# A change to a kernel

A Trainium2 kernel in Tile. Each change is traced through the code before it is run; then its result is given, and at the end why.

## The inputs

From the reference program:

~~~python
D_MODEL = 1024
BATCH = 1
SEQ = 512
DEPTH = 1
MIX_WIDTH = D_MODEL
DIFF_WIDTH = MIX_WIDTH // 2
MLA_WIDTH = MIX_WIDTH - DIFF_WIDTH
DIFF_HEADS = 4
DIFF_HEAD_DIM = DIFF_WIDTH // DIFF_HEADS // 2
DIFF_V_DIM = 2 * DIFF_HEAD_DIM
MLA_HEADS = 4
MLA_V_DIM = MLA_WIDTH // MLA_HEADS
MLA_NOPE_DIM = 128
MLA_ROPE_DIM = 64
MLA_QK_DIM = MLA_NOPE_DIM + MLA_ROPE_DIM
MLA_Q_RANK = 256
MLA_KV_RANK = 128
ROPE_THETA = 10000.0
DIFF_Q_COLS = DIFF_HEADS * 2 * DIFF_HEAD_DIM
DIFF_K_COLS = DIFF_HEADS * 2 * DIFF_HEAD_DIM
DIFF_V_COLS = DIFF_HEADS * DIFF_V_DIM
IN_SPLITS = (DIFF_Q_COLS, DIFF_K_COLS, DIFF_V_COLS, MLA_Q_RANK, MLA_KV_RANK, MLA_ROPE_DIM)
IN_WIDTH = sum(IN_SPLITS)
IN_OFFSETS = tuple(int(o) for o in np.cumsum(IN_SPLITS)[:-1])
N_EXPERTS = 32
TOP_K = 4
D_FF_EXPERT = D_MODEL
SWIGLU_LIMIT = 7.0
SWIGLU_ALPHA = 1.702
MOE_BLOCK = 128
Q_BLOCK = 128
LN_EPS = 1e-5
SUBLN_EPS = 1e-5
MLA_RMS_EPS = 1e-6
DN_ALPHA = (2.0 * DEPTH) ** 0.25
def setup_inputs(seed: int = 0) -> dict:
    key = jax.random.key(seed)
    ks = jax.random.split(key, 24)
    f32 = jnp.float32
    L, D, E, F = DEPTH, D_MODEL, N_EXPERTS, D_FF_EXPERT
    def nrm(k, shape, scale):
        return jax.random.normal(k, shape, f32) * scale
    return {
        "x": nrm(ks[0], (BATCH, SEQ, D), 1.0),
        "positions": jnp.broadcast_to(jnp.arange(SEQ, dtype=jnp.int32), (BATCH, SEQ)),
        "w_in": nrm(ks[1], (L, D, IN_WIDTH), D ** -0.5),
        "lambda_q1": nrm(ks[2], (L, DIFF_HEAD_DIM), 0.1),
        "lambda_k1": nrm(ks[3], (L, DIFF_HEAD_DIM), 0.1),
        "lambda_q2": nrm(ks[4], (L, DIFF_HEAD_DIM), 0.1),
        "lambda_k2": nrm(ks[5], (L, DIFF_HEAD_DIM), 0.1),
        "subln_g": 1.0 + nrm(ks[6], (L, DIFF_V_DIM), 0.02),
        "mla_q_norm_g": 1.0 + nrm(ks[7], (L, MLA_Q_RANK), 0.02),
        "w_uq": nrm(ks[8], (L, MLA_Q_RANK, MLA_HEADS * MLA_QK_DIM), MLA_Q_RANK ** -0.5),
        "mla_kv_norm_g": 1.0 + nrm(ks[9], (L, MLA_KV_RANK), 0.02),
        "w_ukv": nrm(ks[10], (L, MLA_KV_RANK, MLA_HEADS * (MLA_NOPE_DIM + MLA_V_DIM)), MLA_KV_RANK ** -0.5),
        "w_o": nrm(ks[11], (L, MIX_WIDTH, D), MIX_WIDTH ** -0.5 * DN_BETA),
        "ln1_g": 1.0 + nrm(ks[12], (L, D), 0.02),
        "ln1_b": nrm(ks[13], (L, D), 0.02),
        "w_router": nrm(ks[14], (L, D, E), D ** -0.5),
        "b_router": nrm(ks[15], (L, E), 0.01),
        "w_gate_up": nrm(ks[16], (L, E, D, 2 * F), D ** -0.5),
        "b_gate_up": nrm(ks[17], (L, E, 2 * F), 0.01),
        "w_down": nrm(ks[18], (L, E, F, D), F ** -0.5 * DN_BETA),
        "b_down": nrm(ks[19], (L, E, D), 0.01),
        "ln2_g": 1.0 + nrm(ks[20], (L, D), 0.02),
        "ln2_b": nrm(ks[21], (L, D), 0.02),
    }
def setup_inputs(seed=0):
    import zlib
    import numpy as np
    out = dict(_drawn_inputs(seed))
    spreads = {}
    factors = {'lambda_k2': 4.123,
     'subln_g': 15.747,
     'mla_q_norm_g': 8.0,
     'mla_kv_norm_g': 8.0,
     'b_router': 4.527,
     'b_gate_up': 8.0,
     'b_down': 8.0,
     'ln2_g': 8.728,
     'ln2_b': 8.118}
    for name, (base, spread) in spreads.items():
        noise = np.random.default_rng([zlib.crc32(name.encode()), seed]).standard_normal(out[name].shape)
        drawn = base * np.exp(spread * noise) if base else spread * noise
        out[name] = __import__('jax').numpy.asarray(drawn.astype(out[name].dtype))
    for name, factor in factors.items():
        out[name] = (out[name] * factor).astype(out[name].dtype)
    return out
~~~

## The kernel

This version passes the check below. Parts that the changes do not touch are left out, as marked.

~~~python
import math
from contextlib import ExitStack
import numpy as np
import concourse.bass as bass
import concourse.tile as tile
from concourse import mybir
F32 = mybir.dt.float32
F32R = mybir.dt.float32r
BF = mybir.dt.bfloat16
I32 = mybir.dt.int32
U32 = mybir.dt.uint32
AF = mybir.ActivationFunctionType
ALU = mybir.AluOpType
AX = mybir.AxisListType
PSUM = bass.MemoryType.PSUM
DRAM = bass.MemoryType.DRAM
P = 128
S = 512
D = 1024
NT = S // P
KD = D // P
E = 32
FF = 1024
TOPK = 4
# ... lines 25 to 28 left out
SUBLN_EPS = 1e-5
SW = 1.702
LIM = 7.0
# ... lines 32 to 47 stand in the diff
def _two_pi_parts():
    parts, rest = [], 2.0 * math.pi
    for _ in range(4):
        e = math.floor(math.log2(rest)) - 5
        c = math.floor(rest / 2.0 ** e) * 2.0 ** e
        parts.append(c)
# ... lines 54 to 56 left out
def constants():
    c = np.zeros((P, C_END), np.float32)
    def put(name, v):
        a, b = _cols[name]
        c[:len(v), a:b] = v
# ... lines 62 to 66 left out
    put("pc", np.where(p[:, None] // E == np.arange(NT)[None, :], p[:, None] % E, -1))
    put("pm", np.where(p[:, None] // (2 * E) == np.arange(2)[None, :], p[:, None] % E, -1))
    put("iota1", np.broadcast_to(p + 1.0, (P, P)))
    put("ut", p[:, None] < p[None, :])
    tok = p[:, None] + P * np.arange(NT)[None, :]
    v1, v2 = S - tok, TOPK * (S - tok)
    put("rh", np.stack([v1 // 128 * 128, v1 % 128, v2 // 256 * 256, v2 % 256 + 1], -1).reshape(P, 16))
# ... lines 74 to 105 stand in the diff
        while self.nc <= min(i, len(self.src) - 1):
            for _ in self.pieces(4 if self.nc == 0 else self.kn.parts):
                pass
        self.ahead()
    def pieces(self, pieces, in_ring=False):
        kn, i = self.kn, self.nc
# ... lines 112 to 123 stand in the diff
        self.at += 1
        self.conv_to(i + la)
# ... lines 126 to 131 stand in the diff
        self.la_conv, self.parts = 2, 1
        self.loop = True
    def tap(self, name, t):
# ... lines 135 to 142 left out
        self.slots[j] = pool.tile([P, 2048], dt, name=f"raw{j}", tag=f"raw{j}")
        return self.slots[j]
    def release(self, *tiles):
        for t in tiles:
            j, = [j for j, s in self.slots.items() if s is t]
            del self.slots[j]
            self.free.append(j)
    def release_all(self):
        self.slots, self.free = {}, list(range(self.nslots))
    def convert(self, t, a, n, in_ring):
        nc = self.nc
        if in_ring:
            self.limit = NRAW
            hi, lo = self.in_ring = self.raw_slot(F32R), self.raw_slot(F32R)
        else:
            hi = self.hp.tile([P, 2048], F32R, name="whi", tag="whi")
            lo = self.hp.tile([P, 2048], F32R, name="wlo", tag="wlo")
        w = a * n
        def step(j, pieces):
            js = slice(w * j // pieces, w * (j + 1) // pieces)
            nc.scalar.copy(hi[:, js], t[:, js])
            nc.vector.tensor_tensor(lo[:, js], t[:, js], hi[:, js].bitcast(F32), op=ALU.subtract)
        return (hi[:, :w].rearrange("p (a n) -> p a n", a=a), lo[:, :w].rearrange("p (a n) -> p a n", a=a)), step
    def mm3(self, out, l, r, start, stop):
        nc = self.nc
        nc.tensor.matmul(out, l[0], r[0], start=start, stop=False)
        nc.tensor.matmul(out, l[0], r[1], start=False, stop=False)
        nc.tensor.matmul(out, l[1], r[0], start=False, stop=stop)
    def split(self, dst, src, scale=None):
# ... lines 172 to 185 left out
    def tp(self, shape=(P, 512), dt=F32):
        return self.pt.tile(list(shape), dt, name="tp", tag="tp")
# ... lines 188 to 191 left out
        s2 = self.sin[:, t, None, 32:].to_broadcast([P, n, 32])
        b = self.work.tile([P, 512], F32, name="rope_b", tag="rope_b", bufs=1)
        bv = b[:, :n * 64].rearrange("p (n d) -> p n d", d=64)
        nc.vector.tensor_tensor(dst, src, c, op=ALU.mult)
# ... lines 196 to 198 left out
    def bcast(self, ap, n, off=0):
        return bass.AP(tensor=ap.tensor, offset=ap.offset + off, ap=[[0, P], [1, n]])
    def percol(self, ap, n):
        return bass.AP(tensor=ap.tensor, offset=ap.offset, ap=[[1, P], [P, n]])
    def setup(self, ctx):
        nc, tc, i = self.nc, self.tc, self.i
        self.cp = ctx.enter_context(tc.tile_pool(name="const", bufs=1))
        self.sm = ctx.enter_context(tc.tile_pool(name="small", bufs=2))
        self.hp = ctx.enter_context(tc.tile_pool(name="hilo", bufs=3))
        self.ring = ctx.enter_context(tc.tile_pool(name="ring", bufs=1))
        self.nslots = NRAW
        self.release_all()
        self.limit = 6
        self.dp = ctx.enter_context(tc.tile_pool(name="dram", bufs=1, space=DRAM))
        self.x1d = self.dp.tile([S, D], F32, name="x1d")
        self.yd = self.dp.tile([S * TOPK, D], F32, name="yd")
        self.st = Stream(self)
        w_in = i["w_in"][0]
        for c0, c1 in ((1536, 1984), (512, 1024), (0, 512), (1024, 1536)):
            for h in range(2):
                self.st.add(w_in[h * 512:(h + 1) * 512, c0:c1].rearrange("(a p) n -> p a n", p=P), 4, c1 - c0)
            if c0 == 512:
                self.st.add(i["w_uq"][0].rearrange("(a p) n -> p a n", p=P), 2, 768)
                self.st.add(i["w_ukv"][0].rearrange("(a p) n -> p a n", p=P), 1, 1024)
        w_o = i["w_o"][0]
# ... lines 224 to 235 stand in the diff
        tmp = self.tmp = self.hp.tile([P, 2048], F32, name="tmp", tag="wlo")
        nc.sync.dma_start(cst, i["consts"][:, :C_KEEP])
        nc.gpsimd.dma_start(tmp[:, :C_END - C_KEEP], i["consts"][:, C_KEEP:])
        self.c = {k: cst[:, a:b] if b <= C_KEEP else tmp[:, a - C_KEEP:b - C_KEEP] for k, (a, b) in _cols.items()}
        self.ident = self.c["ident"]
        self.pos_i = self.cp.tile([P, NT], I32, name="pos_i")
# ... lines 242 to 251 left out
    def sincos(self, wp):
        nc = self.nc
        pos = self.tmp[:, 904:904 + NT]
# ... lines 255 to 264 left out
        parts = _two_pi_parts()
# ... lines 266 to 318 left out
            xh = w.tile([P, KD, S], F32R, name="xh")
            xl = w.tile([P, KD, S], F32R, name="xl")
# ... lines 321 to 376 left out
            junk = w.tile([P, 256], BF, name="junk")
# ... lines 378 to 461 left out
    def attention(self):
        nc, tc, i = self.nc, self.tc, self.i
        with ExitStack() as cx:
# ... lines 465 to 513 left out
                    mx = self.sm.tile([P, 1], F32, name="mx", tag="mx", bufs=8)
# ... lines 515 to 553 left out
                        junk = w.tile([P, P], BF, name="junk", tag="junk")
# ... lines 555 to 639 left out
            def convert():
                while conv:
                    if next(conv[0], self) is not self:
                        return
                    conv.pop(0)
            done, started, ended, drain = [], [], 0, 0
# ... lines 646 to 648 left out
            for n, (unit, finished) in enumerate(PLAN):
# ... lines 650 to 667 left out
                if unit < 0:
# ... lines 669 to 671 left out
                    elif drain == 2:
# ... lines 673 to 703 left out
    def ln_apply(self, z, st, g, b):
        nc = self.nc
        mv, rs = st
        for n in range(2):
            ns = slice(n * 512, (n + 1) * 512)
# ... lines 709 to 715 left out
    def route_setup(self):
        nc = self.nc
        cp = self.cp
        self.utb = cp.tile([P, P], BF, name="utb")
        self.oneb = cp.tile([P, P], BF, name="oneb")
# ... lines 721 to 726 stand in the diff
        nc.gpsimd.tensor_copy(self.maskw[:, 384:], self.c["mask"])
        self.mhalf = cp.tile([P, 4], F32, name="mhalf")
        nc.gpsimd.memset(self.mhalf, -0.5)
        self.sel = cp.tile([P, NT, E], BF, name="sel")
        self.rk1 = cp.tile([P, NT, E], F32, name="rk1")
        self.gates = cp.tile([P, NT, TOPK], F32, name="gates")
        self.ixf = cp.tile([P, NT, TOPK], F32, name="ixf")
# ... lines 734 to 736 left out
    def route(self, q, ps, br):
        nc, sm = self.nc, self.sm
        lg = sm.tile([P, E], F32, name="lg", tag="lg")
        nc.vector.tensor_tensor(lg, ps[:, :E], br, op=ALU.add)
        mx = sm.tile([P, 8], F32, name="mx8", tag="mx8")
        ix = sm.tile([P, 8], U32, name="ix8", tag="ix8")
# ... lines 743 to 747 left out
            nc.vector.tensor_scalar(wk[:, k], self.c["iotae"], self.ixf[:, q, k:k + 1], float(k + 1),
                                    op0=ALU.is_equal, op1=ALU.mult)
# ... lines 750 to 753 left out
        self.top = mx
    def route2(self, q):
        nc, sm = self.nc, self.sm
        mx = self.top
        nm = sm.tile([P, 1], F32, name="nm", tag="nm")
        gs = sm.tile([P, 1], F32, name="gs", tag="gs")
# ... lines 760 to 768 left out
        ps = self.tp()
        before = sorted(range(NT), key=lambda t: ORDER.rindex(str(t)))
        before = before[:before.index(q)]
# ... lines 772 to 775 left out
    def build(self):
        nc, tc = self.nc, self.tc
        with ExitStack() as ctx:
# ... lines 779 to 787 left out
            self.me = ctx.enter_context(tc.tile_pool(name="me", bufs=1))
            self.xg = [self.me.tile([P, D], F32, name=f"xg{j}") for j in range(2)]
# ... lines 790 to 798 left out
    def moe(self, ctx):
        nc, tc, i = self.nc, self.tc, self.i
        mp = self.mp = ctx.enter_context(tc.tile_pool(name="moe", bufs=1))
        self.pa = ctx.enter_context(tc.tile_pool(name="pa", bufs=3, space=PSUM))
        self.pt = ctx.enter_context(tc.tile_pool(name="pt3", bufs=2, space=PSUM))
        self.biasr = mp.tile([P, 1536], F32R, name="biasr")
        self.v = mp.tile([P, E], F32, name="v")
        self.vi = mp.tile([1, E], I32, name="vi")
        self.oh = mp.tile([P, 2, E], F32, name="oh")
# ... lines 808 to 814 stand in the diff
        self.free.append(NRAW)
# ... lines 816 to 823 stand in the diff
                if b == 0 and k > 0:
                    next(perm, None)
                if b == 1 and k == 0:
                    for _ in perm:
                        pass
                    self.prep((2, 0))
# ... lines 830 to 886 stand in the diff
        if self.loop:
            self.overflow_loop()
        self.tap("yd", self.yd)
# ... lines 890 to 920 stand in the diff
        for t in range(NT):
            nc.vector.tensor_scalar(bd[:, t * E:(t + 1) * E], v, self.c["pc"][:, t:t + 1], None, op0=ALU.is_equal)
        yield
        ps = self.tp()
        for j in range(2):
            src = back if j == 1 else arrays[j].rearrange("p t e -> p (t e)")
            nc.tensor.transpose(ps[:, j * P:(j + 1) * P], src, self.ident)
# ... lines 928 to 930 left out
        ps = self.tp()
        for j in range(2):
            js = slice(j * P, (j + 1) * P)
# ... lines 934 to 937 left out
    def bias_load(self):
# ... lines 939 to 942 left out
        gu, dn = i["b_gate_up"][0], i["b_down"][0]
        self.braw = []
        for parts, tag in ((((0, gu[:, :FF]),), "s"), (((0, gu[:, FF:1536]), (1, gu[:, 1536:])), "u"),
                           (((1, dn),), "y")):
# ... lines 947 to 951 left out
    def bias_part(self, n):
# ... lines 953 to 955 left out
        for g, c, w in (((0, 0, 1024),), ((0, 1024, 512), (1, 0, 512)), ((1, 512, 1024),))[n]:
            rows, rest = slice(64 * g, 64 * g + 64), slice(64 * g + 32, 64 * g + 64)
            cs = slice(c, c + w)
            nc.scalar.copy(b[rows, cs], t[rows, :w])
            nc.gpsimd.tensor_tensor(b[rest, cs], t[rest, :w], b[rest, cs].bitcast(F32), op=ALU.subtract)
    def acc(self):
        return self.pa.tile([P, D], F32, name="acc", tag="acc")
    def prep(self, u):
        for t in range(NT):
            self.prep_tile(u, t)
    def prep_tile(self, u, t):
        nc = self.nc
        B = self.blk.setdefault(u, {})
# ... lines 969 to 978 stand in the diff
        for j in range(2):
            oh = B["oh"][j] if "oh" in B else self.oh[:, j, b:b + 1]
            B["sel"].append(self.mp.tile([P, P], F32R, name="selw", tag="selw", bufs=6))
            self.nc.vector.tensor_scalar(B["sel"][j], self.oneb, oh, None, op0=ALU.mult)
    def prep2(self, u):
        nc = self.nc
        B = self.blk[u]
        m = B["mk"] = B.pop("m")
        ps = self.tp()
        for t in range(NT):
            rh = B["rh"][:, t] if "rh" in B else self.rh[:, t, u[0]]
            nc.tensor.matmul(ps[:, :4], m[:, t], rh, start=t == 0, stop=t == NT - 1)
# ... lines 991 to 1009 stand in the diff
        gs = slice(4 * g, 4 * g + 4)
        hi, lo = dst[0][:, gs], dst[1][:, gs]
        tps = self.tp()
        for k in range(4):
            nc.tensor.transpose(tps[:, k * P:(k + 1) * P], src[:, k * P:(k + 1) * P], self.ident)
        v = tps.rearrange("p (k t) -> p k t", k=4)
        nc.scalar.activation(hi, v, AF.Copy, scale=1.0 if scale is None else scale)
        if scale is None:
            nc.vector.tensor_tensor(lo, v, hi.bitcast(F32), op=ALU.subtract)
        else:
            nc.vector.scalar_tensor_tensor(lo, v, scale, hi.bitcast(F32), op0=ALU.mult, op1=ALU.subtract)
# ... lines 1021 to 1181 stand in the diff
        for j in range(2):
            B["oh"].append(mp.tile([P, 1], F32, name="ohj", tag=f"ohj{j}"))
            nc.vector.tensor_scalar(B["oh"][j], self.c["pm"][:, j:j + 1], 0.0, oh[:, 2:3], op0=ALU.is_ge, op1=ALU.mult)
        self.ei = mp.tile([1, 1], I32, name="ei", tag="ei")
        nc.vector.tensor_copy(self.ei, oh[:1, 1:2])
        at = mp.tile([P, E], F32, name="oat", tag="oat")
        nc.vector.tensor_scalar(at, self.v, oh[:, 1:2], None, op0=ALU.is_equal)
        atb = at[:, None, :].to_broadcast([P, NT, E])
        tmp = mp.tile([P, NT, E], F32, name="otmp", tag="otmp")
        rk = B["rk"] = mp.tile([P, NT], F32, name="ork", tag="ork")
        nc.vector.tensor_tensor(tmp, self.rk1, atb, op=ALU.mult)
        self.reduce_add(rk, tmp)
        nc.vector.tensor_scalar(rk, rk, oh[:, 0:1], None, op0=ALU.subtract)
        rh = B["rh"] = mp.tile([P, NT, 4], BF, name="orh", tag="orh")
        nc.vector.tensor_copy(rh, self.c["rh"].rearrange("p (t c) -> p t c", t=NT))
        nc.vector.tensor_tensor(tmp, self.rh[:, :, :, 3], atb, op=ALU.mult)
        self.reduce_add(rh[:, :, 3], tmp)
# ... lines 1199 to 1201 left out
                                                  max_val=E - 1)
        return self.reg[b]
# ... lines 1204 to 1222 stand in the diff
        n = nc.values_load(self.nloop[:1, :1], min_val=0, max_val=NPAIR)
        keep = self.st
# ... lines 1225 to 1231 stand in the diff
            self.prep2(u)
            self.gather(u)
# ... lines 1234 to 1241 stand in the diff
            self.tail_again()
        self.st = keep
    def tail_gb(self, n):
        nc = self.nc
        if n == 0:
            gb = self.gb = self.spare(F32)
            self.lng2, self.lnb2 = gb[:, :D], gb[:, D:]
        ps = self.tp()
# ... lines 1250 to 1261 left out
        nc.vector.tensor_reduce(self.gw, gk, axis=AX.X, op=ALU.add)
# ... lines 1263 to 1275 left out
    def tail_more(self):
        yv = self.yd.rearrange("(t p k) d -> t p (k d)", p=P, k=TOPK)
        while len(self.ys) < 2 * NT and self.used < self.nslots:
            t, j = divmod(len(self.ys), 2)
            self.ys.append(self.raw_slot())
            self.nc.sync.dma_start(self.ys[-1], yv[t, :, j * 2 * D:(j + 1) * 2 * D])
    def tail(self, b):
        nc = self.nc
        B = self.blk[b, 0]
        one = self.one
        dg = self.dg
        mt = one[:, 1536:].rearrange("p (t s) -> p t s", t=NT)
        sm = self.sm
        mf = self.mp.tile([P, NT, P], F32, name="mf", tag="s")
        nc.gpsimd.tensor_copy(mf, B["mk"])
        ps = self.tp()
# ... lines 1292 to 1296 left out
        nc.vector.tensor_copy(tok[:, :1], B["idx"][:, 0:1])
        nc.vector.tensor_scalar(tok[:, :1], tok[:, :1], 1.0, None, op0=ALU.add)
        tok4 = sm.tile([P, NT], F32, name="tok4")
        nc.vector.tensor_scalar(tok4, self.c["kv"], -float(P), tok[:, :1], op0=ALU.mult, op1=ALU.add)
# ... lines 1301 to 1397 left out
~~~

## The check

Each version is built for the chip and then run in the instruction-level simulator with its race detector on. The run must end, and the outputs must be finite and agree with the reference within bounds. A version can fail by a data race, a semaphore race, a deadlock, NaN or inf, wrong values, a read of memory that it has not written, or a refusal by the build. The simulator fills memory that was never written with NaN and refuses most reads of bytes that still belong to an earlier tile. Tile gives a tile its slot at its first write; tiles of one tag take their slots in the order in which the code first writes them, while other ready work may be reordered; a deadlock over slots is found when the kernel is built.

## Change 1, to the kernel above

~~~diff
--- before.py
+++ after.py
@@ -32,16 +32,32 @@
 SILU_LIM = SW * LIM / (1.0 + math.exp(-SW * LIM))
 NEG = -3.0e38
 MAGIC = 12582912.0
-NPAIR = 3 * E
-DBL = (10, 21)
+NPAIR = 4 * E
 NRAW = 11
-ORDER = "03000000330333313221121111122222"
+KINDS = "HHTLHLHLLDLTHLHLHLLDLTHLHTHLHHLH"
+UNITS = {"D": "HL", "H": "H", "L": "L", "T": "T"}
+WAYS = {"H": 1, "L": 2, "T": 4}
+SLOTS = {k: P // w for k, w in WAYS.items()}
+CAP = {k: sum(SLOTS[u] for u in v) for k, v in UNITS.items()}
+assert len(KINDS) == E and KINDS[:2] == "HH" and KINDS[-1] == "H"
+assert all(set(KINDS[b - 2:b] + KINDS[b + 1:b + 3]) <= set("LT") for b in range(E) if KINDS[b] == "D")
+def units(b):
+    return [(b, j) for j in range(len(UNITS[KINDS[b]]) if b < E else 1)]
+def kind(u):
+    return UNITS[KINDS[u[0]]][u[1]] if u[0] < E else "H"
+def ways(u):
+    return WAYS[kind(u)]
+def halved(b):
+    ks = [kind(u) for u in units(b)]
+    return "H" in ks, ks != ["H"]
+ORDER = "03000000330333313221111121122222"
 FINISH = "00011021111111101220110211120110211"
 PLAN = [(int(ORDER[n]) if n < len(ORDER) else -1, int(c)) for n, c in enumerate(FINISH)]
 _cols = {}
 _n = 0
 for _name, _w in (("ident", P), ("pc", NT), ("pm", 2), ("rh", 16), ("e1", 34), ("dsel", P), ("off", 2),
-                  ("iotae", E), ("kv", TOPK), ("invf", 32), ("iota1", P), ("ut", P), ("mask", P)):
+                  ("iotae", E), ("kv", TOPK), ("part", 3), ("rankpos", E), ("cappos", E), ("keys", E), ("ec", 1),
+                  ("invf", 32), ("iota1", P), ("iotas", 2 * P), ("ut", P), ("mask", P)):
     _cols[_name] = (_n, _n + _w)
     _n += _w
 C_KEEP, C_END = _cols["invf"][0], _n
@@ -74,32 +90,37 @@
     q = np.arange(NPAIR)
     e1 = np.zeros((NPAIR, 34))
     e1[:, :E] = q[:, None] % E == np.arange(E)[None, :]
-    e1[:, 32] = P * (q // E + 1)
+    e1[:, 32] = P * (q // E)
     e1[:, 33] = q % E
     put("e1", e1)
     put("dsel", p[None, :] % E == q[:, None] % E)
     put("off", np.broadcast_to(np.array([S, S * TOPK]), (P, 2)))
     put("iotae", np.broadcast_to(np.arange(E), (P, E)))
+    put("iotas", np.broadcast_to(np.concatenate([p % 64, p % 32]) + 1.0, (P, 2 * P)))
+    put("part", p[:, None] // np.array([P, 64, 32]))
+    by_room = [0, 1] + sorted(range(2, E), key=lambda b: -CAP[KINDS[b]])
+    rank = np.zeros(E)
+    rank[by_room] = np.arange(E)
+    put("rankpos", np.broadcast_to(rank, (P, E)))
+    put("cappos", np.broadcast_to([CAP[k] for k in KINDS], (P, E)))
+    put("keys", np.broadcast_to(np.where(np.arange(E) < 2, 2.0 ** (21 - np.arange(E)), 0) + E - 1 - np.arange(E), (P, E)))
+    put("ec", np.where(p < E, p, 0)[:, None])
     put("kv", np.broadcast_to(np.arange(TOPK), (P, TOPK)))
     return c
 class Stream:
     def __init__(self, kn):
         self.kn, self.src, self.raw, self.cv = kn, [], {}, {}
         self.nd = self.nc = self.at = 0
-    def add(self, src, a, n):
-        self.src.append((src, a, n))
+    def add(self, src, a, n, use=(True, False)):
+        self.src.append((src, a, n, use))
     def ahead(self, most=None):
         kn = self.kn
         while self.nd < len(self.src) and kn.used < kn.limit and (most is None or self.nd <= most):
-            src, a, n = self.src[self.nd]
+            src, a, n, use = self.src[self.nd]
             t = kn.raw_slot()
             v = t[:, :a * n].rearrange("p (a n) -> p a n", a=a)
             src = src() if callable(src) else src
-            if isinstance(src, list):
-                for j, s in enumerate(src):
-                    kn.nc.sync.dma_start(v[:, j].rearrange("p (g m) -> p g m", g=2), s)
-            else:
-                kn.nc.sync.dma_start(v, src)
+            kn.nc.sync.dma_start(v, src)
             self.raw[self.nd] = (t, a, n)
             self.nd += 1
     def conv_to(self, i):
@@ -112,12 +133,18 @@
         self.ahead()
         self.nc += 1
         t, a, n = self.raw.pop(i)
-        self.cv[i], step = kn.convert(t, a, n, in_ring)
-        for j in range(pieces):
-            step(j, pieces)
-            if j < pieces - 1:
-                yield
-        kn.release(t)
+        split, whole = self.src[i][3]
+        parts = (None, None)
+        if split:
+            parts, step = kn.convert(t, a, n, in_ring)
+        self.cv[i] = (*parts, t[:, :a * n].rearrange("p (a n) -> p a n", a=a), t) if whole else parts
+        if split:
+            for j in range(pieces):
+                step(j, pieces)
+                if j < pieces - 1:
+                    yield
+        if not whole:
+            kn.release(t)
         self.ahead()
     def take(self, la=0):
         i = self.at
@@ -126,6 +153,10 @@
         return self.cv.pop(i)
     def next(self):
         return self.take(self.kn.la_conv)
+    def done(self, wc):
+        if len(wc) > 2:
+            self.kn.release(wc[3])
+            self.ahead()
 class Kernel:
     def __init__(self, tc, ins, out, dbg=None):
         self.tc, self.nc, self.i, self.out, self.dbg = tc, tc.nc, ins, out, dbg
@@ -224,12 +255,9 @@
         for h in range(4):
             self.st.add(w_o[h * 256:(h + 1) * 256].rearrange("(a p) n -> p a n", p=P), 2, 1024)
         self.blk, self.reg = {}, {}
-        self.phases = []
         for b in range(E):
-            self.phases += [(b, 0), (b, 1)] if b in DBL else [(b, None)]
-        for b, h in self.phases:
-            self.add_gu(self.st, b, h)
-            if h != 1 and b > 0:
+            self.add_gu(self.st, b)
+            if b > 0:
                 self.add_d(self.st, b - 1)
         self.add_d(self.st, E - 1)
         cst = self.cp.tile([P, C_KEEP], F32, name="cst")
@@ -721,6 +749,9 @@
         self.iob = cp.tile([P, P], BF, name="iob")
         nc.gpsimd.tensor_copy(self.utb, self.c["ut"])
         nc.gpsimd.tensor_copy(self.iob, self.c["iota1"])
+        iobs = cp.tile([P, 2 * P], BF, name="iobs")
+        nc.gpsimd.tensor_copy(iobs, self.c["iotas"])
+        self.iow = {1: self.iob, 2: iobs[:, :P], 4: iobs[:, P:]}
         nc.gpsimd.memset(self.oneb, 1.0)
         self.maskw = cp.tile([P, 512], BF, name="maskw")
         nc.gpsimd.memset(self.maskw[:, :384], 0.0)
@@ -808,7 +839,6 @@
         nc.gpsimd.tensor_copy(self.v, self.c["iotae"])
         for j in range(2):
             nc.gpsimd.tensor_scalar(self.oh[:, j], self.v, self.c["pm"][:, j:j + 1], None, op0=ALU.is_equal)
-        phases = self.phases
         self.load_xT((0, 0))
         self.bias_load()
         self.nslots += 1
@@ -816,8 +846,7 @@
         self.limit = self.nslots
         self.parts = 2
         perm, over = self.permute(), self.overflow_setup()
-        for i, (b, h) in enumerate(phases):
-            after = phases[i + 1] if i + 1 < len(phases) else (None, None)
+        for b in range(E):
             def between(k):
                 if b == 0 and k in (2, 4, 6):
                     self.bias_part(k // 2 - 1)
@@ -830,57 +859,34 @@
                 if b == 1 and k == 2:
                     self.prep2((2, 0))
                     self.gather((2, 0))
-                if k == 1 and h != 1:
+                if k == 1:
                     self.prep_sel(b)
-                if b > 0 and h != 1 and b + 2 < E:
-                    if k == (3 if b == 1 else 1):
-                        self.prep((b + 2, 0))
-                    if k == (5 if b == 1 else 4):
-                        self.prep2((b + 2, 0))
-                        self.gather((b + 2, 0))
-                    if k == 5 and b + 2 in DBL:
-                        self.prep((b + 2, 1))
-                    if k == 6 and b + 2 in DBL:
-                        self.prep2((b + 2, 1))
-                        self.gather((b + 2, 1))
-                if k == 3:
-                    if h == 1:
-                        self.load_aT_half(b, 0)
-                    elif b > 0:
-                        (self.load_aT_half if b - 1 in DBL else self.load_aT)(b - 1, 1)
-                if k == 5 and h == 1:
-                    self.load_xT((b + 1, 0), True)
+                if b > 0 and b + 2 < E:
+                    for u in units(b + 2):
+                        if k == ((5 if u[1] else 3 if b == 1 else 1)):
+                            self.prep(u)
+                        if k == ((6 if u[1] else 5 if b == 1 else 4)):
+                            self.prep2(u)
+                            self.gather(u)
+                if k == 3 and b > 0:
+                    self.load_aT(b - 1)
                 if b == E - 1 and k > 3:
                     self.tail_gb(k - 4)
                 if k > 4 and b > 1:
                     next(over, None)
-            if b + 2 in DBL or b == E - 2:
+            if b == E - 2:
                 self.limit -= 1
-            if after[1] == 0:
-                self.limit -= 1
-            if h == 0:
-                self.limit -= 2
-            if h is None:
-                self.gu(b, between)
-                self.swiglu(b)
-            else:
-                self.gu_half(b, h, between)
-                self.swiglu_half(b, h)
-            if "xs" in self.blk[b, 0]:
-                self.release(self.blk[b, 0]["xs"])
-            if h == 1:
-                self.release(self.blk[b, 1]["xs"])
-            if h != 1 and after[0] is not None:
-                if after[1] != 1:
-                    self.load_xT((after[0], 0))
-            if h != 1 and b > 0:
-                def within(k):
-                    if k == 2 and after[1] == 0:
-                        self.load_xT((after[0], 1), True)
-                self.down(b - 1, within)
+            self.gu(b, between)
+            for u in units(b):
+                self.swiglu(u)
+            if b + 1 < E:
+                for u in units(b + 1):
+                    self.load_xT(u)
+            if b > 0:
+                self.down(b - 1)
                 self.y_out(b - 1)
         b = E - 1
-        self.load_aT(b, 1)
+        self.load_aT(b)
         self.tail_load()
         self.down(b)
         self.tail(b)
@@ -890,31 +896,37 @@
     def permute(self):
         nc, mp = self.nc, self.mp
         y = mp.tile([P, D], F32, name="y", tag="y", bufs=2)
-        cc, a, bd = y[:, :E], y[:, E:2 * E], y[:, P:2 * P]
+        bd = y[:, P:2 * P]
         flat, back = y[:, 256:512], y[:, 512:640]
+        cc, key, gt, mt, junk = (y[:, 640 + E * j:640 + E * (j + 1)] for j in range(5))
+        col = mp.tile([P, 4], F32, name="pcol")
+        self.cnt, kcol, rank, cap = (col[:, j:j + 1] for j in range(4))
+        self.first = mp.tile([P, 2], F32, name="first")
         arrays = (self.rk1, self.rh[:, :, :, 3])
         nc.gpsimd.tensor_copy(back.rearrange("p (t e) -> p t e", t=NT), arrays[1])
         ps = self.tp()
         for t in range(NT):
             nc.tensor.matmul(ps[:, :E], self.oneb, self.sel[:, t], start=t == 0, stop=t == NT - 1)
         yield
-        sm = self.sm
-        mx = sm.tile([P, 8], F32, name="mx8", tag="mx8")
-        ix = sm.tile([P, 8], U32, name="ix8", tag="ix8")
+        own = self.c["e1"][:, :E]
+        def pick(out, row):
+            nc.vector.scalar_tensor_tensor(junk, row, 1.0, own, op0=ALU.mult, op1=ALU.mult, accum_out=out)
         nc.vector.tensor_copy(cc, ps[:, :E])
-        nc.vector.memset(cc[:, :2], -1.0)
-        nc.vector.max(mx, cc)
-        nc.vector.max_index(ix, mx, cc)
-        top = self.heavy = mp.tile([P, 2], F32, name="heavy")
-        nc.vector.tensor_copy(top, ix[:, :2])
+        nc.vector.scalar_tensor_tensor(key, cc, float(E), self.c["keys"], op0=ALU.mult, op1=ALU.add)
+        pick(self.cnt, cc)
+        pick(kcol, key)
+        nc.vector.tensor_scalar(gt, key, kcol, None, op0=ALU.is_gt)
+        nc.vector.tensor_reduce(rank, gt, axis=AX.X, op=ALU.add)
+        nc.vector.tensor_scalar(mt, self.c["rankpos"], rank, None, op0=ALU.is_equal)
         yield
-        d = sm.tile([P, 1], F32, name="pmd")
+        ps = self.tp()
+        nc.tensor.matmul(ps[:, :E], self.c["ec"].to_broadcast([P, P]), mt, start=True, stop=True)
+        nc.vector.scalar_tensor_tensor(junk, mt, 1.0, self.c["cappos"], op0=ALU.mult, op1=ALU.mult, accum_out=cap)
+        nc.vector.tensor_tensor(self.first[:, :1], cap, self.c["e1"][:, 32:33], op=ALU.add)
+        nc.vector.tensor_copy(self.first[:, 1:], self.c["e1"][:, 33:34])
+        yield
         v = self.v
-        for j, pos in enumerate(DBL):
-            nc.vector.tensor_scalar(a, v, top[:, j:j + 1], None, op0=ALU.is_equal)
-            nc.vector.scalar_tensor_tensor(a, self.c["iotae"], float(pos), a, op0=ALU.is_equal, op1=ALU.subtract)
-            nc.vector.tensor_tensor(d, top[:, j:j + 1], v[:, pos:pos + 1], op=ALU.subtract)
-            nc.vector.scalar_tensor_tensor(v, a, d, v, op0=ALU.mult, op1=ALU.add)
+        nc.vector.tensor_copy(v, ps[:, :E])
         nc.vector.tensor_copy(self.vi, v[:1])
         for j in range(2):
             nc.vector.tensor_scalar(self.oh[:, j], v, self.c["pm"][:, j:j + 1], None, op0=ALU.is_equal)
@@ -969,10 +981,12 @@
         if "m" not in B:
             B["m"] = self.me.tile([P, NT, P], BF, name="m", tag="m", bufs=2)
         col = B["rk"][:, t:t + 1] if "rk" in B else self.rk1[:, t, u[0]:u[0] + 1]
+        io = self.iow[ways(u)]
         if u[1]:
-            nc.vector.tensor_scalar(B["m"][:, t], self.iob, float(P), col, op0=ALU.add, op1=ALU.is_equal)
+            nc.vector.tensor_scalar(B["m"][:, t], io, float(SLOTS[kind((u[0], 0))]), col, op0=ALU.add,
+                                    op1=ALU.is_equal)
         else:
-            nc.vector.tensor_scalar(B["m"][:, t], self.iob, col, None, op0=ALU.is_equal)
+            nc.vector.tensor_scalar(B["m"][:, t], io, col, None, op0=ALU.is_equal)
     def prep_sel(self, b):
         B = self.blk[b, 0]
         B["sel"] = []
@@ -991,19 +1005,25 @@
         v = self.me.tile([P, 2], F32, name="lv", tag="lv")
         nc.vector.tensor_reduce(v, ps[:, :4].rearrange("p (a b) -> p a b", a=2), axis=AX.X, op=ALU.add)
         B["idx"] = self.me.tile([P, 2], I32, name="idx", tag="idx", bufs=6)
-        nc.vector.tensor_tensor(B["idx"], self.c["off"], v, op=ALU.subtract)
+        n = ways(u)
+        if n > 1:
+            nc.vector.tensor_tensor(v, self.c["off"], v, op=ALU.subtract)
+            part = self.c["part"][:, n // 2:n // 2 + 1].to_broadcast([P, 2])
+            nc.vector.scalar_tensor_tensor(B["idx"], v, float(n), part, op0=ALU.mult, op1=ALU.add)
+        else:
+            nc.vector.tensor_tensor(B["idx"], self.c["off"], v, op=ALU.subtract)
+    @staticmethod
+    def rows(d, n):
+        return d.rearrange("s (a n) -> (s a) n", a=n) if n > 1 else d
     def gather(self, u):
         nc = self.nc
         B = self.blk[u]
-        if u[1]:
-            B["gs"] = self.spare(F32)
-        B["xg"] = B["gs"][:, :D] if u[1] else self.xg[u[0] % 2]
+        n = ways(u)
+        B["xg"] = self.xg[(u[0] + 1) % 2][:, 512:] if u[1] else self.xg[u[0] % 2][:, :D // n]
         nc.gpsimd.indirect_dma_start(
-            out=B["xg"], out_offset=None, in_=self.x1d,
-            in_offset=bass.IndirectOffsetOnAxis(ap=B["idx"][:, 0:1], axis=0), bounds_check=S - 1, oob_is_err=False)
-    def pair(self, tag, slot=None):
-        if slot is not None:
-            return tuple(slot[:, j * D:(j + 1) * D].rearrange("p (k t) -> p k t", k=KD) for j in range(2))
+            out=B["xg"], out_offset=None, in_=self.rows(self.x1d, n),
+            in_offset=bass.IndirectOffsetOnAxis(ap=B["idx"][:, 0:1], axis=0), bounds_check=n * S - 1, oob_is_err=False)
+    def pair(self, tag):
         return tuple(self.mp.tile([P, KD, P], F32R, name=tag + c, tag=tag + c) for c in "hl")
     def to_T(self, dst, g, src, scale=None):
         nc = self.nc
@@ -1021,161 +1041,166 @@
     def spare(self, dt=F32R):
         self.limit += 1
         return self.raw_slot(dt)
-    def load_xT(self, u, spare=False):
+    def operand(self, u, tag, src, scale=None):
+        n = ways(u)
+        if n == 1:
+            t = self.pair(tag)
+            for g in range(2):
+                self.to_T(t, g, src[:, g * 512:(g + 1) * 512], scale)
+            return t
+        nc, w = self.nc, D // n
+        if "room" in self.blk[u]:
+            t = self.blk[u]["room"][:, 512:].rearrange("p (k h s) -> p k h s", k=w // P, h=n)
+        else:
+            t = self.mp.tile([P, w // P, n, P // n], F32, name=tag + "s", tag="aTl" if u[1] else tag + "h")
+        tps = self.tp()
+        for k in range(w // P):
+            nc.tensor.transpose(tps[:, k * P:(k + 1) * P], src[:, k * P:(k + 1) * P], self.ident)
+        nc.scalar.activation(t, tps[:, :w].rearrange("p (k h s) -> p k h s", k=w // P, h=n), AF.Copy,
+                             scale=1.0 if scale is None else scale)
+        return t
+    def load_xT(self, u):
         B = self.blk[u]
-        if spare:
-            B["xs"] = self.spare()
-        B["xT"] = self.pair("xT", B.get("xs"))
-        for g in range(2):
-            self.to_T(B["xT"], g, B["xg"][:, g * 512:(g + 1) * 512])
-        if u[1]:
-            self.release(B["gs"])
-    def load_aT(self, b, _):
-        B = self.blk[b, 0]
-        B["aT"] = self.pair("aT")
-        for g in range(2):
-            self.to_T(B["aT"], g, B["a"][:, g * 512:(g + 1) * 512], 1.0 / SW)
-    def load_aT_half(self, b, h):
-        for j in range(2):
-            B = self.blk[b, j]
-            if h == 0:
-                if j:
-                    B["as"] = self.spare()
-                B["aT"] = self.pair("aT", B.get("as"))
-            self.to_T(B["aT"], h, B["a"], 1.0 / SW)
+        B["xT"] = self.operand(u, "xT", B["xg"])
+    def load_aT(self, b):
+        for u in units(b):
+            B = self.blk[u]
+            B["aT"] = self.operand(u, "aT", B["a"], 1.0 / SW)
     def mm_bias(self, o, b, c, start, stop):
         j, c = divmod(c, 1536)
         self.nc.tensor.matmul(o, self.blk[b, 0]["sel"][j], self.biasr[:, c:c + 512], start=start, stop=stop)
+    def mm_parts(self, u, o, lT, rs, start, stop):
+        n = P // ways(u)
+        for i, r in enumerate(rs):
+            self.nc.tensor.matmul(o[n * i:n * i + n], lT, r, start=start, stop=stop)
+    def bias_parts(self, u, o, cs, w, start, stop):
+        n = P // ways(u)
+        for i, c in enumerate(cs):
+            j, c = divmod(c, 1536)
+            self.nc.tensor.matmul(o[n * i:n * i + n], self.blk[u[0], 0]["sel"][j].bitcast(F32)[:, :n],
+                                  self.biasr.bitcast(F32)[:, c:c + w], start=start, stop=stop)
     def gu(self, b, between):
-        B = self.blk[b, 0]
-        B["g"] = [self.acc(), self.acc()]
-        xh, xl = B["xT"]
+        for u in units(b):
+            self.blk[u]["g"] = [self.acc() for _ in range(2 if ways(u) == 1 else 1)]
         for k in range(KD):
             between(k)
-            wh, wl = self.st.next()
-            for h in range(2):
+            wc = self.st.next()
+            last = k == KD - 1
+            for u in units(b):
+                B, n = self.blk[u], ways(u)
+                if n == 1:
+                    (xh, xl), (wh, wl) = B["xT"], wc[:2]
+                    for h in range(2):
+                        for g in range(2):
+                            c = g * FF + h * 512
+                            o = B["g"][h][:, g * 512:(g + 1) * 512]
+                            self.mm3(o, (xh[:, k], xl[:, k]), (wh[:, 0, c:c + 512], wl[:, 0, c:c + 512]), k == 0,
+                                     False)
+                            if last:
+                                self.mm_bias(o, b, c, False, True)
+                    continue
+                lT, acc, w = B["xT"][:, k % (KD // n), k // (KD // n)], B["g"][0], FF // n
+                wg = wc[2][:, 0].rearrange("p (g q m) -> p g q m", g=2, q=n)
+                if n == 4:
+                    self.mm_parts(u, acc[:, :512].rearrange("p (g m) -> p g m", g=2), lT,
+                                  [wg[:, :, i] for i in range(n)], k == 0, False)
                 for g in range(2):
-                    c = g * FF + h * 512
-                    o = B["g"][h][:, g * 512:(g + 1) * 512]
-                    self.mm3(o, (xh[:, k], xl[:, k]), (wh[:, 0, c:c + 512], wl[:, 0, c:c + 512]), k == 0, False)
-                    if k == KD - 1:
-                        self.mm_bias(o, b, c, False, True)
-    def gu_half(self, b, h, between):
-        Bs = [self.blk[b, j] for j in range(2)]
-        for B in Bs:
-            B["g"] = self.acc()
-        for q in range(KD // 2):
-            between(2 * q)
-            between(2 * q + 1)
-            wh, wl = self.st.next()
-            for B in Bs:
-                xh, xl = B["xT"]
+                    gs = slice(g * w, (g + 1) * w)
+                    if n == 2:
+                        self.mm_parts(u, acc[:, gs], lT, [wg[:, g, i] for i in range(n)], k == 0, False)
+                    if last:
+                        self.bias_parts(u, acc[:, gs], [g * FF + i * w for i in range(n)], w, False,
+                                        g == 1 or n == 2)
+            self.st.done(wc)
+    def act(self, ps, s, u, w=512):
+        nc = self.nc
+        nc.scalar.activation(s, ps[:, :w], AF.Silu, scale=SW)
+        nc.vector.tensor_scalar(u, ps[:, w:2 * w], LIM + 1.0, 1.0 - LIM, op0=ALU.min, op1=ALU.max)
+        nc.vector.scalar_tensor_tensor(u, s, SILU_LIM, u, op0=ALU.min, op1=ALU.mult)
+    def swiglu(self, u):
+        B, n = self.blk[u], ways(u)
+        if u[1]:
+            s = self.mp.tile([P, FF // n], F32, name="s2", tag="s")
+            B["room"] = self.mp.tile([P, D], F32, name="u2", tag="xTl")
+            a = B["room"][:, :512]
+        else:
+            s, a = (self.mp.tile([P, FF], F32, name=t, tag=t) for t in "su")
+        w = FF // n if n > 1 else 512
+        for j, acc in enumerate(B["g"]):
+            js = slice(j * w, (j + 1) * w)
+            self.act(acc, s[:, js], a[:, js], w)
+        B["a"] = a[:, :FF // n]
+    def down(self, b):
+        for u in units(b):
+            B, n = self.blk[u], ways(u)
+            w = D // n
+            B["d"] = self.acc()[:, :w]
+            if n == 1:
+                for j in range(2):
+                    self.mm_bias(B["d"][:, j * 512:(j + 1) * 512], b, 2 * FF + j * 512, True, False)
+            else:
+                self.bias_parts(u, B["d"], [2 * FF + i * w for i in range(n)], w, True, False)
+        for q in range(4):
+            wc = self.st.next()
+            if b == E - 1:
+                self.tail_more()
+            for u in units(b):
+                B, n = self.blk[u], ways(u)
                 for j in range(2):
                     k = 2 * q + j
-                    for g in range(2):
-                        gs = slice(g * 512, (g + 1) * 512)
-                        o = B["g"][:, gs]
-                        self.mm3(o, (xh[:, k], xl[:, k]), (wh[:, j, gs], wl[:, j, gs]), k == 0, False)
-                        if k == KD - 1:
-                            self.mm_bias(o, b, g * FF + h * 512, False, True)
-    def act(self, ps, s, u):
-        nc = self.nc
-        nc.scalar.activation(s, ps[:, :512], AF.Silu, scale=SW)
-        nc.vector.tensor_scalar(u, ps[:, 512:], LIM + 1.0, 1.0 - LIM, op0=ALU.min, op1=ALU.max)
-        nc.vector.scalar_tensor_tensor(u, s, SILU_LIM, u, op0=ALU.min, op1=ALU.mult)
-    def act_tiles(self):
-        return [self.mp.tile([P, FF], F32, name=n, tag=n) for n in ("s", "u")]
-    def swiglu(self, b):
-        B = self.blk[b, 0]
-        s, u = self.act_tiles()
-        B["a"] = u
-        for n in range(2):
-            ns = slice(n * 512, (n + 1) * 512)
-            self.act(B["g"][n], s[:, ns], u[:, ns])
-    def swiglu_half(self, b, h):
-        s, u = self.act_tiles()
-        for j in range(2):
-            B = self.blk[b, j]
-            ns = slice(j * 512, (j + 1) * 512)
-            B["a"] = u[:, ns]
-            self.act(B["g"], s[:, ns], u[:, ns])
-    def down(self, b, within=None):
-        nc = self.nc
-        Bs = [self.blk[b, j] for j in range(2) if (b, j) in self.blk]
-        for B in Bs:
-            B["d"] = self.acc()
-            for n in range(2):
-                self.mm_bias(B["d"][:, n * 512:(n + 1) * 512], b, 2 * FF + n * 512, True, False)
-        for h in range(4):
-            if within:
-                within(h)
-            wh, wl = self.st.next()
-            if b == E - 1:
-                self.tail_more()
-            for B in Bs:
-                ah, al = B["aT"]
-                for j in range(2):
-                    k = 2 * h + j
-                    for n in range(2):
-                        ns = slice(n * 512, (n + 1) * 512)
-                        self.mm3(B["d"][:, ns], (ah[:, k], al[:, k]), (wh[:, j, ns], wl[:, j, ns]), False,
-                                 k == KD - 1)
-        if "as" in Bs[-1]:
-            self.release(Bs[-1]["as"])
+                    if n == 1:
+                        (ah, al), (wh, wl) = B["aT"], wc[:2]
+                        for i in range(2):
+                            ns = slice(i * 512, (i + 1) * 512)
+                            self.mm3(B["d"][:, ns], (ah[:, k], al[:, k]), (wh[:, j, ns], wl[:, j, ns]), False,
+                                     k == KD - 1)
+                    else:
+                        w = D // n
+                        self.mm_parts(u, B["d"], B["aT"][:, k % (KD // n), k // (KD // n)],
+                                      [wc[2][:, j, i * w:(i + 1) * w] for i in range(n)], False, k == KD - 1)
+            self.st.done(wc)
     def y_out(self, b):
         nc = self.nc
-        for u in [(b, j) for j in range(2) if (b, j) in self.blk]:
+        for u in units(b):
             B = self.blk.pop(u)
-            y = self.mp.tile([P, D], F32, name="y", tag="y", bufs=2)
+            y = self.mp.tile([P, D], F32, name="y", tag="y", bufs=2)[:, :D // ways(u)]
             nc.scalar.copy(y, B["d"])
-            self.scatter(y, B)
-    def scatter(self, y, B):
+            self.scatter(y, B, ways(u))
+    def scatter(self, y, B, n=1):
         self.nc.gpsimd.indirect_dma_start(
-            out=self.yd, out_offset=bass.IndirectOffsetOnAxis(ap=B["idx"][:, 1:2], axis=0), in_=y, in_offset=None,
-            bounds_check=S * TOPK - 1, oob_is_err=False)
+            out=self.rows(self.yd, n), out_offset=bass.IndirectOffsetOnAxis(ap=B["idx"][:, 1:2], axis=0), in_=y,
+            in_offset=None, bounds_check=n * S * TOPK - 1, oob_is_err=False)
     def overflow_setup(self):
         nc, mp = self.nc, self.mp
-        e1 = self.c["e1"][:NPAIR]
-        ps = self.tp()
-        for t in range(NT):
-            nc.tensor.matmul(ps[:, :E], self.oneb, self.sel[:, t], start=t == 0, stop=t == NT - 1)
-        yield
-        junk = mp.tile([P, E], F32, name="oj", tag="oj")
-        cnt = mp.tile([P, 1], F32, name="ocnt", tag="ocnt")
-        nc.vector.scalar_tensor_tensor(junk[:NPAIR], ps[:NPAIR, :E], 1.0, e1[:, :E], op0=ALU.mult, op1=ALU.mult,
-                                       accum_out=cnt[:NPAIR])
         f = mp.tile([P, 1], F32, name="of", tag="of")
         fb = mp.tile([P, 1], BF, name="ofb", tag="ofb")
-        nc.vector.tensor_tensor(f[:NPAIR], cnt[:NPAIR], e1[:, 32:33], op=ALU.is_gt)
-        for j in range(2):
-            nc.vector.tensor_tensor(cnt, self.c["pc"][:, :1], self.heavy[:, j:j + 1], op=ALU.not_equal)
-            nc.vector.tensor_tensor(f[:NPAIR], f[:NPAIR], cnt[:NPAIR], op=ALU.mult)
-        nc.vector.tensor_copy(fb[:NPAIR], f[:NPAIR])
+        nc.vector.tensor_tensor(f, self.cnt, self.first[:, :1], op=ALU.is_gt)
+        nc.vector.tensor_copy(fb, f)
         yield
         ps = self.tp()
-        nc.tensor.matmul(ps[:, :1], self.oneb[:NPAIR], fb[:NPAIR], start=True, stop=True)
-        nc.tensor.matmul(ps[:NPAIR, 1:2], self.utb[:NPAIR, :NPAIR], fb[:NPAIR], start=True, stop=True)
+        nc.tensor.matmul(ps[:, :1], self.oneb, fb, start=True, stop=True)
+        nc.tensor.matmul(ps[:, 1:2], self.utb, fb, start=True, stop=True)
         self.posf = mp.tile([P, 1], F32, name="posf")
-        nc.vector.scalar_tensor_tensor(self.posf[:NPAIR], ps[:NPAIR, 1:2], 1.0, f[:NPAIR], op0=ALU.add, op1=ALU.mult)
+        nc.vector.scalar_tensor_tensor(self.posf, ps[:, 1:2], 1.0, f, op0=ALU.add, op1=ALU.mult)
         self.cj = mp.tile([P, 1], F32, name="cj")
         nc.vector.memset(self.cj, 1.0)
         self.nloop = mp.tile([1, 1], I32, name="nloop")
         nc.vector.tensor_copy(self.nloop, ps[:1, :1])
         yield
         self.dselb = mp.tile([P, P], BF, name="dselb")
-        nc.vector.tensor_copy(self.dselb[:NPAIR], self.c["dsel"][:NPAIR])
+        nc.vector.tensor_copy(self.dselb, self.c["dsel"])
     def overflow(self, j):
         nc, mp = self.nc, self.mp
         B = self.blk[E, 0] = {}
         o = mp.tile([P, 1], BF, name="oo", tag="oo")
         of = mp.tile([P, 1], F32, name="oof", tag="oof")
-        nc.vector.tensor_scalar(of[:NPAIR], self.posf[:NPAIR], j, None, op0=ALU.is_equal)
-        nc.vector.tensor_copy(o[:NPAIR], of[:NPAIR])
+        nc.vector.tensor_scalar(of, self.posf, j, None, op0=ALU.is_equal)
+        nc.vector.tensor_copy(o, of)
         r = mp.tile([P, 2], BF, name="orr", tag="orr")
-        nc.vector.tensor_scalar(r[:NPAIR], self.c["e1"][:NPAIR, 32:], of[:NPAIR], None, op0=ALU.mult)
+        nc.vector.tensor_scalar(r, self.first, of, None, op0=ALU.mult)
         ps = self.tp()
-        nc.tensor.matmul(ps[:, :2], self.oneb[:NPAIR], r[:NPAIR], start=True, stop=True)
-        nc.tensor.matmul(ps[:, 2:3], self.dselb[:NPAIR], o[:NPAIR], start=True, stop=True)
+        nc.tensor.matmul(ps[:, :2], self.oneb, r, start=True, stop=True)
+        nc.tensor.matmul(ps[:, 2:3], self.dselb, o, start=True, stop=True)
         oh = mp.tile([P, 3], F32, name="oh", tag="oh")
         nc.vector.tensor_copy(oh, ps[:, :3])
         B["oh"] = []
@@ -1204,19 +1229,14 @@
     def at(self, name, b):
         w = self.i[name][0]
         return w[b:b + 1] if b < 2 else w[bass.ds(self.expert_reg(b), 1)]
-    def add_gu(self, st, b, h=None):
-        if h is None:
-            for k in range(KD):
-                st.add(lambda k=k: self.at("w_gate_up", b)[:, k * P:(k + 1) * P].rearrange("a p n -> p a n"), 1, 2 * FF)
-        else:
-            for q in range(KD // 2):
-                st.add(lambda q=q: [self.at("w_gate_up", b)[:, k * P:(k + 1) * P]
-                                    .rearrange("o p (g m) -> p (o g) m", g=2)[:, :, h * 512:(h + 1) * 512]
-                                    for k in (2 * q, 2 * q + 1)], 2, 1024)
+    def add_gu(self, st, b):
+        for k in range(KD):
+            st.add(lambda k=k: self.at("w_gate_up", b)[:, k * P:(k + 1) * P].rearrange("a p n -> p a n"), 1, 2 * FF,
+                   halved(b))
     def add_d(self, st, b):
         for h in range(4):
             st.add(lambda h=h: self.at("w_down", b)[:, h * 256:(h + 1) * 256]
-                   .rearrange("o (a p) n -> p (o a) n", p=P), 2, D)
+                   .rearrange("o (a p) n -> p (o a) n", p=P), 2, D, halved(b))
     def overflow_loop(self):
         nc, tc = self.nc, self.tc
         b, u = E, (E, 0)
@@ -1225,7 +1245,7 @@
         self.release_all()
         with tc.For_i(0, n, 1):
             self.st = Stream(self)
-            self.overflow(self.cj[:NPAIR])
+            self.overflow(self.cj)
             self.add_gu(self.st, b)
             self.add_d(self.st, b)
             self.prep(u)
@@ -1234,8 +1254,8 @@
             self.load_xT(u)
             self.prep_sel(b)
             self.gu(b, lambda k: None)
-            self.swiglu(b)
-            self.load_aT(b, 1)
+            self.swiglu(u)
+            self.load_aT(b)
             self.down(b)
             self.y_out(b)
             nc.vector.tensor_scalar(self.cj, self.cj, 1.0, None, op0=ALU.add)
~~~

### Trace

1. Hunks in order.
- Constants: `NPAIR` 96→128; `KINDS` and its helpers; new columns `part`, `rankpos`, `cappos`, `keys`, `ec` (kept) and `iotas` (in `tmp`).
- `e1[:, 32]` loses its +1 chunk.
- `Stream`: a `use` pair, an optional split, the raw slot held until `done`.
- `setup`: one phase per position. `route_setup`: `iobs`, `iow`.
- `moe`: the schedule of prep, gather, load, down.
- `permute`: ranks by count; `self.cnt`, `self.first`, `v`, `vi`.
- `prep_tile`, `prep2`, `gather`: 128, 64 or 32 slots, split rows.
- `operand`, `load_xT`, `load_aT`: tags xTh, xTl, aTh, aTl, `room`.
- `gu`, `act`, `swiglu`, `down`, `y_out`, `scatter`: PSUM slices by partition group.
- Overflow: full 128 partitions, `first`.

2. `KINDS` has 32 letters, with D at 9 and 19. Positions 7, 8, 10, 11 are L, L, L, T and 17, 18, 20, 21 are L, L, L, T, so the asserts hold. `CAP` is 192, 128, 64, 32.

3. Constants in `tmp` grow from 416 columns to 672. `pos = self.tmp[:, 904:904 + NT]` starts above that. The neighbouring scratch of `sincos` is left out, so another overlap can be neither shown nor excluded. `iotas` is read beside `iota1`, `ut` and `mask`.

4. Stream, kind H: `halved` gives (True, False), so `parts` is the old pair and the raw slot is released as before. For L and T it is (False, True): nothing is converted and `cv` holds `(None, None, view, t)`. For D both are kept. Can retained slots starve the stream? `la_conv` is 2, so at most three raw slots wait in `cv`; with the limit near 12 others stay free, and `done` releases `wc[3]`, the tile object itself. No cycle arises, since the readers that a later DMA into a slot waits for, conversions or matmuls, are already placed.

5. `permute`: `cc` is equal on all partitions because `oneb` is all ones. The largest key is 2^21 + 512·32 + 31, below 2^24, so it is exact. Experts 0 and 1 get ranks 0 and 1; ties are split by `E - 1 - e`. Row q holds the rank of expert q%32; `mt` marks its position; the product with `ec` (zero for q ≥ 32) yields each position's expert once. `junk`, `key`, `gt` and `mt` are each written before being read, in y columns 640 to 800, beyond `back` at 640.

6. Is `vi` written before an expert register for position 2 is needed? Stream indices from the first expert are gu0 0–7, gu1 8–15, d0 16–19, gu2 from 20. `vi` is now written on the fourth `next(perm)`, at k=4 of b=0. At k=5 conversion reaches index 7 and twelve raw slots reach 19; index 20 is first requested at k=6. Code order therefore has the write first, two trips early. The `ps` held over the new yield meets no other `tp` in between: the printed b=0 steps there are only `bias_part`.

7. Slots: for L, `iow[2]` repeats 1..64, so columns c and c+64 of `m` pick the same token. `idx` becomes 2·tok + p//64 through `part` column 1; for T it is 4·tok + p//32 through column 2. `rows` splits each row in that order. An empty slot gives n·512 + part, beyond `n * S - 1`, and is dropped; the scatter bound agrees, with 4·2048 exact in fp32. D's second unit adds 128, so ranks 129..192.

8. `xg`: at b=9 the H half takes `xg[1]` whole and the L half `xg[0][:, 512:]`; 8 and 10 are L and use `xg[0][:, :512]`. Those regions are disjoint; position 12 gathers the whole of `xg[0]` in trip 10, after (9,1) was transposed in trip 8. The first write of `xg` is left out, as it was for the old gathers' dropped rows.

9. `operand` for n=2: partition h·64+s holds half h, so the transpose of chunk k gives `[feature, h, s]`, global chunk 4h+k. `gu` reads `[k % 4, k // 4]`, which agrees. For n=4 it is `[k % 2, k // 2]`.

10. PSUM, n=4: `o[32i:32i+32]` is 2×256 columns, one 2 KiB bank. `start` is issued once in each quadrant and clears only those quadrants, as the Trainium skill's PSUM page says. Bias adds 256 columns per g without start. For n=2 each group covers two quadrants and each g its own bank. In `down`, bias starts and the weights accumulate. Bias columns never straddle 1536, since c advances by 256 or 512. Starts 0, 32, 64, 96 are the column-tile positions the Trainium skill's TensorE page lists, and different column tiles may share a bank. The operands here are plain fp32: the tiles are F32 and `sel`, `biasr` are bitcast. `raw_slot`'s default dtype is left out; `convert` subtracts `hi.bitcast(F32)` from it.

11. PSUM slots: three `acc` of two banks plus two `tp` fill eight. `gu(9)` takes all three after `y_out(7)`; `swiglu` drains them before `down(8)`. `down(9)` takes two after `gu(10)`'s one is drained. No wait cycle appears.

12. Tags around D. Trip 8: `load_xT((9,0))` fills xTh and xTl, and `(9,1)` takes aTl; `down(7)` uses only aTh, since 7 is L. Trip 9: `load_aT(8)` takes aTh; after `gu(9)`, `room` takes xTl, and `s2` follows `s`, which its readers have finished. `load_xT` of 10 takes xTh. Trip 10: `load_aT(9)` takes aTh and aTl, released after `gu(9)` and `down(8)`; the L half writes `room[:, 512:]` from `room[:, :512]`. Position 11, T, takes xTh only; 12, H, needs xTl after `down(9)`. Every wait points backwards.

13. Evacuation: T uses `ps[:, :256]` and `ps[:, 256:512]`, both written. `idx` has at most about five live against six buffers, `sel` four against six, `m` two.

14. Overflow: `first` is cap + 128·chunk, at most 576; 32, 64, 128 and 192 plus multiples of 128 are exact in bf16. Four chunks cover 512 tokens from any cap. With `NPAIR` 128 all rows of `e1`, `dsel`, `posf`, `of` and `o` are written. `cj` passed whole is a [P, 1] scalar, as `B["oh"][j]` already is.

15. Space: `const` grows by 400 bytes of columns and 512 of `iobs`; `oj`, `ocnt` and `heavy` go. The total cannot be formed.

16. Weighing: no printed line yields a fault. The riskiest new accesses are the D unit's borrowed slots, closed by the assert on neighbouring kinds together with `tag="aTl" if u[1]`, and the partition-offset matmuls, closed by per-quadrant starts. Remaining doubt lies in unseen `tmp` scratch, space and builder checks on the stride-0 `ec` operand. The forecast is a pass.

Verdict before the run: it passes the check (chance of passing: 77 in 100).

### Result

The version passed the check. It also gave the right result on a Trainium2 chip.

## Why change 1 passed

A near version deadlocked:

~~~text
DeadlockException: Deadlock detected!
Tile tp_4947 (needed by I-4948, InstMatmult from kernel.py::1055) is waiting for a slot of tag 'tp' (without tag= or offset=, a tile's tag is its name) of pool 'pt3' (bufs=2); all of that tag's slots are held by tp_4932, tp_4939.
Tile aTl_4931 (needed by I-4938, InstTensorScalarPtr from kernel.py::1040) is waiting for a slot of tag 'aTl' (without tag= or offset=, a tile's tag is its name) of pool 'moe' (bufs=1); all of that tag's slots are held by u2_4850.
[cut]
~~~

From that version to this one:

~~~diff
--- before.py
+++ after.py
@@ -1050,5 +1050,8 @@
             return t
         nc, w = self.nc, D // n
-        t = self.mp.tile([P, w // P, n, P // n], F32, name=tag + "s", tag={"xT": "aTl", "aT": "xTl"}[tag] if u[1] else tag + "h")
+        if "room" in self.blk[u]:
+            t = self.blk[u]["room"][:, 512:].rearrange("p (k h s) -> p k h s", k=w // P, h=n)
+        else:
+            t = self.mp.tile([P, w // P, n, P // n], F32, name=tag + "s", tag="aTl" if u[1] else tag + "h")
         tps = self.tp()
         for k in range(w // P):
@@ -1107,5 +1110,6 @@
                         self.mm_parts(u, acc[:, gs], lT, [wg[:, g, i] for i in range(n)], k == 0, False)
                     if last:
-                        self.bias_parts(u, acc[:, gs], [g * FF + i * w for i in range(n)], w, False, True)
+                        self.bias_parts(u, acc[:, gs], [g * FF + i * w for i in range(n)], w, False,
+                                        g == 1 or n == 2)
             self.st.done(wc)
     def act(self, ps, s, u, w=512):
@@ -1118,5 +1122,6 @@
         if u[1]:
             s = self.mp.tile([P, FF // n], F32, name="s2", tag="s")
-            a = self.mp.tile([P, FF // n], F32, name="u2", tag="aTl")
+            B["room"] = self.mp.tile([P, D], F32, name="u2", tag="xTl")
+            a = B["room"][:, :512]
         else:
             s, a = (self.mp.tile([P, FF], F32, name=t, tag=t) for t in "su")
~~~

The place most likely to break is the aT load of a two-unit position such as 9, an H and an L.

In the near version `swiglu` put the L unit's activation `u2` in tag `aTl`, which has one slot. `load_aT(9)` handles the H unit first: `pair("aT")` needs `aTl` for its low half, written by the `scalar_tensor_tensor` in `to_T`. That write waits for `u2`, whose last readers are the L unit's transposes, later in code. Those need a `tp` slot, and both are held by the H unit's two groups: the first until that same write has read it, the second until the next such write, into the same `aTl` tile, has read it.

The message names this ring: `aTl_4931` waits on `u2_4850`, and `tp_4947` (the transpose) waits on `tp_4932` and `tp_4939`. The rule, a slot passes on only after its holder's last reader, is Tile's; the message shows only that the slots are still held.

Here `B["room"] = self.mp.tile([P, D], F32, name="u2", tag="xTl")` takes `xTl`, whose last readers are the matmuls of `gu(9)`. `aTl` then last held the L unit's xT, also finished in `gu(9)`, so the H unit's write proceeds. The L unit's aT goes into `room[:, 512:]` and needs no new slot. The neighbour assert lets 10 and 11 be only L or T, and those kinds leave `xTl` alone until position 12, after `down(9)`.

The trace in hindsight. Step 12 decided it: it put `room` in `xTl`, freed `aTl` after `gu(9)` for `load_aT(9)` and followed `xTl` to position 12. Step 16's closing line, `tag="aTl" if u[1]`, is the incomplete part as to this deadlock: the near version also put the L unit's xT in `aTl`; the line that differs decisively for the deadlock is the `xTl` tag of `room`.

Recounted and holding: 416 to 672 columns, index 20 at k=6, 576 as the largest threshold, 400 and 512 bytes. Steps 3, 8, 10, 15 and 16 left points open on unseen lines, totals or builder checks; the pass and the right chip result settle the scratch overlap, the space and the stride-0 `ec` operand for this input.

To carry over. When a change parks a value in a one-slot tag borrowed from another operand, check that no earlier instruction in code order needs that tag while the value's readers come later, above all if those readers need PSUM slots the blocked instruction holds.
